# Layer-1 gate chunk and start of sparse attention: last gate tile moved to a free score-side area, last selection step and first output-weight loads rescheduled

A Trainium2 kernel in raw Bass, reviewed for correctness before it was run.

## The reference

~~~python
import jax, jax.numpy as jnp
from jax import lax
import numpy as np
D_MODEL = 1024
BATCH = 1
SEQ = 1024
DEPTH = 2
N_MIXERS = 2
PLE_DIM = 256
ROPE_THETA = 10000.0
NORM_EPS = 1e-6
Q_BLOCK = 128
MLA_HEADS = 8
MLA_Q_RANK = 256
MLA_KV_RANK = 256
MLA_NOPE_DIM = 128
MLA_ROPE_DIM = 64
MLA_V_DIM = 128
MLA_WIDTH = MLA_HEADS * MLA_V_DIM
MLA_SPLITS = [MLA_Q_RANK, MLA_Q_RANK + MLA_KV_RANK, MLA_Q_RANK + MLA_KV_RANK + MLA_ROPE_DIM]
MLA_IN = MLA_Q_RANK + MLA_KV_RANK + MLA_ROPE_DIM + MLA_WIDTH
DSA_HEADS = 8
DSA_KV_HEADS = 2
DSA_HEAD_DIM = 128
DSA_WIDTH = DSA_HEADS * DSA_HEAD_DIM
IDX_HEADS = 8
IDX_DIM = 64
TOPK_MAX = 256
DSA_SIZES = [DSA_WIDTH, DSA_KV_HEADS * DSA_HEAD_DIM, DSA_KV_HEADS * DSA_HEAD_DIM,
             IDX_HEADS * IDX_DIM, IDX_DIM, IDX_HEADS, DSA_WIDTH]
DSA_SPLITS = [int(v) for v in np.cumsum(DSA_SIZES)[:-1]]
DSA_IN = int(sum(DSA_SIZES))
N_MLA_LAYERS = (DEPTH + 1) // 2
N_DSA_LAYERS = DEPTH // 2
kernel_name = "hybrid_mla_dsa_gated_ple"
def rmsnorm(x, g):
    xf = x.astype(jnp.float32)
    y = xf * lax.rsqrt(jnp.mean(xf * xf, axis=-1, keepdims=True) + NORM_EPS)
    return (y * g.astype(jnp.float32)).astype(x.dtype)
def rope(x, pos):
    d = x.shape[-1]
    half = d // 2
    inv = 1.0 / (ROPE_THETA ** (jnp.arange(half, dtype=jnp.float32) / half))
    ang = pos.astype(jnp.float32)[..., None] * inv
    ang = ang.reshape(ang.shape[:2] + (1,) * (x.ndim - 3) + (half,))
    cos, sin = jnp.cos(ang), jnp.sin(ang)
    xf = x.astype(jnp.float32)
    x1, x2 = xf[..., :half], xf[..., half:]
    return jnp.concatenate([x1 * cos - x2 * sin, x2 * cos + x1 * sin], axis=-1).astype(x.dtype)
def sweep_query_blocks(fn, batch, seq):
    out = lax.map(fn, jnp.arange(seq // Q_BLOCK))
    out = jnp.moveaxis(out, 0, 1)
    return out.reshape((batch, seq) + out.shape[3:])
def mla_attention(q_lat, q_pe, c_kv, k_pe):
    B, S = c_kv.shape[:2]
    scale = (MLA_NOPE_DIM + MLA_ROPE_DIM) ** -0.5
    key_pos = jnp.arange(S)
    def block(i):
        start = i * Q_BLOCK
        ql = lax.dynamic_slice_in_dim(q_lat, start, Q_BLOCK, axis=1)
        qp = lax.dynamic_slice_in_dim(q_pe, start, Q_BLOCK, axis=1)
        s = (jnp.einsum('bqhc,bkc->bhqk', ql, c_kv)
             + jnp.einsum('bqhr,bkr->bhqk', qp, k_pe)).astype(jnp.float32) * scale
        qpos = start + jnp.arange(Q_BLOCK)
        causal = key_pos[None, :] <= qpos[:, None]
        s = jnp.where(causal[None, None], s, -jnp.inf)
        pr = jax.nn.softmax(s, axis=-1).astype(c_kv.dtype)
        return jnp.einsum('bhqk,bkc->bqhc', pr, c_kv)
    return sweep_query_blocks(block, B, S)
def mla_branch(h, pos, w_in, q_norm, kv_norm, w_uq, w_uk, w_uv, w_out):
    B, S, _ = h.shape
    c_q, c_kv, k_pe, z = jnp.split(h @ w_in, MLA_SPLITS, axis=-1)
    c_q = rmsnorm(c_q, q_norm)
    c_kv = rmsnorm(c_kv, kv_norm)
    q = (c_q @ w_uq).reshape(B, S, MLA_HEADS, MLA_NOPE_DIM + MLA_ROPE_DIM)
    q_nope, q_pe = q[..., :MLA_NOPE_DIM], q[..., MLA_NOPE_DIM:]
    q_pe = rope(q_pe, pos)
    k_pe = rope(k_pe, pos)
    q_lat = jnp.einsum('bshn,chn->bshc', q_nope, w_uk)
    o_lat = mla_attention(q_lat, q_pe, c_kv, k_pe)
    o = jnp.einsum('bshc,chv->bshv', o_lat, w_uv).reshape(B, S, MLA_WIDTH)
    return (o * jax.nn.silu(z)) @ w_out
def dsa_attention(q, k, v, q_idx, k_idx, w_idx, top_k):
    B, S = k.shape[:2]
    G = DSA_KV_HEADS
    R = DSA_HEADS // DSA_KV_HEADS
    scale = DSA_HEAD_DIM ** -0.5
    key_pos = jnp.arange(S)
    gather = jax.vmap(lambda a, ix: a[ix])
    def block(i):
        start = i * Q_BLOCK
        qpos = start + jnp.arange(Q_BLOCK)
        causal = key_pos[None, :] <= qpos[:, None]
        qi = lax.dynamic_slice_in_dim(q_idx, start, Q_BLOCK, axis=1)
        wi = lax.dynamic_slice_in_dim(w_idx, start, Q_BLOCK, axis=1).astype(jnp.float32)
        logits = jnp.einsum('bqhd,bkd->bqhk', qi, k_idx).astype(jnp.float32) * (IDX_DIM ** -0.5)
        score = jnp.einsum('bqhk,bqh->bqk', jax.nn.relu(logits), wi * (IDX_HEADS ** -0.5))
        score = jnp.where(causal[None], score, -jnp.inf)
        _, idx = lax.top_k(score, top_k)
        valid = idx <= qpos[None, :, None]
        k_sel = gather(k, idx)
        v_sel = gather(v, idx)
        qb = lax.dynamic_slice_in_dim(q, start, Q_BLOCK, axis=1).reshape(B, Q_BLOCK, G, R, DSA_HEAD_DIM)
        s = jnp.einsum('bqgrd,bqkgd->bqgrk', qb, k_sel).astype(jnp.float32) * scale
        s = jnp.where(valid[:, :, None, None, :], s, -jnp.inf)
        pr = jax.nn.softmax(s, axis=-1).astype(v.dtype)
        o = jnp.einsum('bqgrk,bqkgd->bqgrd', pr, v_sel)
        return o.reshape(B, Q_BLOCK, DSA_HEADS, DSA_HEAD_DIM)
    return sweep_query_blocks(block, B, S)
def dsa_branch(h, pos, w_in, w_out):
    B, S, _ = h.shape
    q, k, v, qi, ki, wi, z = jnp.split(h @ w_in, DSA_SPLITS, axis=-1)
    q = rope(q.reshape(B, S, DSA_HEADS, DSA_HEAD_DIM), pos)
    k = rope(k.reshape(B, S, DSA_KV_HEADS, DSA_HEAD_DIM), pos)
    v = v.reshape(B, S, DSA_KV_HEADS, DSA_HEAD_DIM)
    qi = rope(qi.reshape(B, S, IDX_HEADS, IDX_DIM), pos)
    ki = rope(ki, pos)
    top_k = min(TOPK_MAX, S // 4)
    o = dsa_attention(q, k, v, qi, ki, wi, top_k).reshape(B, S, DSA_WIDTH)
    return (o * jax.nn.silu(z)) @ w_out
def setup_inputs(seed: int = 0) -> dict:
    key = jax.random.key(seed)
    ks = jax.random.split(key, 20)
    def w(k, shape, fan_in):
        return jax.random.normal(k, shape, jnp.float32) * (fan_in ** -0.5)
    def gain(k, shape):
        return 1.0 + 0.02 * jax.random.normal(k, shape, jnp.float32)
    x = jax.random.normal(ks[0], (BATCH, SEQ, D_MODEL), jnp.float32)
    p = jax.random.normal(ks[1], (DEPTH, BATCH, SEQ, PLE_DIM), jnp.float32)
    offset = jax.random.randint(ks[2], (BATCH, 1), 0, 1024, dtype=jnp.int32)
    positions = jnp.arange(SEQ, dtype=jnp.int32)[None, :] + offset
    return {
        "x": x,
        "p": p,
        "positions": positions,
        "norm_in": gain(ks[3], (DEPTH, D_MODEL)),
        "mla_w_in": w(ks[4], (N_MLA_LAYERS, D_MODEL, MLA_IN), D_MODEL),
        "mla_q_norm": gain(ks[5], (N_MLA_LAYERS, MLA_Q_RANK)),
        "mla_kv_norm": gain(ks[6], (N_MLA_LAYERS, MLA_KV_RANK)),
        "mla_w_uq": w(ks[7], (N_MLA_LAYERS, MLA_Q_RANK, MLA_HEADS * (MLA_NOPE_DIM + MLA_ROPE_DIM)), MLA_Q_RANK),
        "mla_w_uk": w(ks[8], (N_MLA_LAYERS, MLA_KV_RANK, MLA_HEADS, MLA_NOPE_DIM), MLA_KV_RANK),
        "mla_w_uv": w(ks[9], (N_MLA_LAYERS, MLA_KV_RANK, MLA_HEADS, MLA_V_DIM), MLA_KV_RANK),
        "mla_w_out": w(ks[10], (N_MLA_LAYERS, MLA_WIDTH, D_MODEL), MLA_WIDTH),
        "dsa_w_in": w(ks[11], (N_DSA_LAYERS, D_MODEL, DSA_IN), D_MODEL),
        "dsa_w_out": w(ks[12], (N_DSA_LAYERS, DSA_WIDTH, D_MODEL), DSA_WIDTH),
        "ple_w_proj": w(ks[13], (DEPTH, PLE_DIM, D_MODEL), PLE_DIM),
        "ple_norm": gain(ks[14], (DEPTH, D_MODEL)),
        "ple_w_gate": w(ks[15], (DEPTH, D_MODEL, D_MODEL), D_MODEL),
        "final_norm": gain(ks[16], (D_MODEL,)),
    }
def reference(x, p, positions, norm_in, mla_w_in, mla_q_norm, mla_kv_norm, mla_w_uq,
              mla_w_uk, mla_w_uv, mla_w_out, dsa_w_in, dsa_w_out, ple_w_proj,
              ple_norm, ple_w_gate, final_norm):
    for i in range(DEPTH):
        h = rmsnorm(x, norm_in[i])
        j = i // N_MIXERS
        if i % N_MIXERS == 0:
            y = mla_branch(h, positions, mla_w_in[j], mla_q_norm[j], mla_kv_norm[j],
                           mla_w_uq[j], mla_w_uk[j], mla_w_uv[j], mla_w_out[j])
        else:
            y = dsa_branch(h, positions, dsa_w_in[j], dsa_w_out[j])
        x = x + y
        gate = jax.nn.sigmoid(rmsnorm(x, ple_norm[i]) @ ple_w_gate[i])
        x = x + (p[i] @ ple_w_proj[i]) * gate
    return rmsnorm(x, final_norm)
_drawn_inputs = setup_inputs
def setup_inputs(seed=0):
    import zlib
    import numpy as np
    out = dict(_drawn_inputs(seed))
    spreads = {}
    factors = {'norm_in': 8.0,
     'mla_q_norm': 8.0,
     'mla_kv_norm': 8.0,
     'ple_norm': 78.048,
     'final_norm': 23.399}
    for name, (base, spread) in spreads.items():
        noise = np.random.default_rng([zlib.crc32(name.encode()), seed]).standard_normal(out[name].shape)
        drawn = base * np.exp(spread * noise) if base else spread * noise
        out[name] = __import__('jax').numpy.asarray(drawn.astype(out[name].dtype))
    for name, factor in factors.items():
        out[name] = (out[name] * factor).astype(out[name].dtype)
    return out
~~~

## The kernel before

This version passed the check below.

Parts that the change does not touch are left out, as marked.

~~~python
from contextlib import ExitStack
import numpy as np
import concourse.bass as bass
from concourse import mybir
ALU = mybir.AluOpType
ACT = mybir.ActivationFunctionType
F32 = mybir.dt.float32
F32R = mybir.dt.float32r
U32 = mybir.dt.uint32
I32 = mybir.dt.int32
AX_X = mybir.AxisListType.X
P = 128
S = 1024
D = 1024
T = S // P
KD = D // P
CW = 512
HEADS = 8
RANK = 256
NOPE, ROPE_D = 128, 64
MLA_SCALE = float(np.float32((NOPE + ROPE_D) ** -0.5))
HD = 128
DSA_SCALE = float(np.float32(HD ** -0.5))
KV_HEADS = 2
GROUP = HEADS // KV_HEADS
IDX_HEADS, IDX_DIM = 8, 64
IDX_SCALE = float(IDX_DIM ** -0.5)
W_IDX_SCALE = float(np.float32(IDX_HEADS ** -0.5))
TOPK = 256
FULL = TOPK // P
PLE = 256
EPS = 1e-6
NEG = -3.0e38
HALF = HD // 2
NFREQ = HALF
SCORE_AT = [P * t * (t + 1) // 2 for t in range(T + 1)]
SPREAD = T - FULL
SEARCH = [3, 4, 6, 2, 5, 7]
ACT_TILES = [2, 5, 7]
SELECT = [6, 4, 7, 3, 5, 2]
TWO_PI = 2 * np.pi
RAW_SLOTS = 3
WARM = 22
OG_EARLY = {0: {0: [5, 6, 7], 1: [5, 6, 7], 2: [5, 6]}, 1: {t: [3, 4, 5] for t in range(3)}}
FIRST_AT = {3: 0, 4: 1, 5: 2, 6: 3, 7: 4}
# ... lines 46 to 50 left out
SMALL = 2
SEQ = {
# ... lines 53 to 62 left out
RES = ["ring0", "ring1", "headW"]
CHUNKS = [(lay, i) + c for lay in (0, 1) for i, c in enumerate(SEQ[lay])]
DMA_SEMS = (["raw_ld%d" % i for i in range(RAW_SLOTS)] + ["first_ld%d" % i for i in FIRST_AT.values()] +
# ... lines 66 to 68 left out
PLAIN_SEMS = ["a_full", "b_full", "hi", "lo", "sq", "rstd", "xn", "w", "zs", "rot_in", "rot",
# ... lines 70 to 76 left out
def plan():
# ... lines 78 to 81 left out
    granules = [0]
    def add(kind, incs=None, ring=None, jobs=0, freed=None, wide=False, **kw):
        s = Step()
        s.kind, s.before = kind, dict(now)
# ... lines 86 to 130 left out
    def ahead(chunk, job):
        for d in ([0, 1] if job == 0 else [job + 1] if job + 1 < KD else []):
            w(chunk, d)
    def small_piece(kind, res, k, **kw):
        g = granules[0]
        granules[0] += 1
# ... lines 137 to 139 left out
        return s.after["w"]
    def small_w(kind, res, pieces=2, **kw):
        return [small_piece(kind, res, k, **kw) for k in range(pieces)]
    lo_at = {}
    def norm_a(t, slot, ready, gain):
# ... lines 145 to 149 left out
    def gain(which):
        return add("gain", {"gain": 1}, which=which, reader=read_by.get("G"))
    def split4(src, slot, ready, cols=CW, **kw):
        return add("split4", {"b_full": 1, "hi": 1, "lo": 1}, ring="B", jobs=1, freed=["lo"],
                   src=src, slot=slot, ready=ready, cols=cols, **kw)
    def chunk_of(lay, i):
        return next(c for c in CHUNKS if c[:2] == (lay, i))
    def next_chunk(lay, i):
        at = [c[:2] for c in CHUNKS].index((lay, i)) + 1
        return CHUNKS[at] if at < len(CHUNKS) else None
    def wo_head(lay, i, t):
        c = chunk_of(lay, i)
        s = add("wo_head", ring="A", jobs=1, freed=["xadd"], buf=c[6], t=t, ready=early_lo[t],
                heads=OG_EARLY[lay][t], w_ready=[w_after[(lay, i, d)] for d in range(KD)])
# ... lines 164 to 168 left out
    early_lo, wo_banks = {}, {}
    def proj(lay, i, job, freed, incs, **kw):
        c = chunk_of(lay, i)
        half = {"z": job // 4, "kpe": job, "kiwi": job}.get(c[2])
        tiles = [job] if half is None else range(4 * half, 4 * half + 4)
        if "parts" not in kw:
            kw["parts"] = None
        begun = kw.get("begun")
        s = add("proj", dict(incs, a_full=1), ring=kw.pop("ring", "A"), jobs=0 if begun is not None else 1, freed=freed,
                lay=lay, chunk=i, name=c[2], cols=c[5],
                buf=c[6], job=job, half=half, w_ready=[w_after[(lay, i, d)] for d in range(KD)],
                act=max(lo_at[("act", t)] for t in tiles), **kw)
        if begun is not None:
            s.banks, s.free = [begun], [[]]
        read_by[RES[c[6]]] = ("a_full", s.after["a_full"])
        return s
    add("start", {"x_ld0": 1, "consts": 1})
    def x_split(half, d):
        s = add("x_split", {"x_ld%d" % (half * KD + d): 1, "hi": 1, "lo": 1}, half=half, d=d)
        x_parts[half].append(s.after["lo"])
        for t in range(4 * half, 4 * half + 4):
            lo_at[("act", t)] = s.after["lo"]
    def x_square(half, d):
        add("x_square", {"xsq": 1, "xacc": 1 if d else 0}, half=half, d=d)
    x_parts = [[], []]
    def z_chunk(lay, i, base, prefetch=True, extra=None):
        for job in range(8):
            if prefetch:
                ahead(next_chunk(lay, i), job)
            slot = job % 2
            if lay == 0:
                proj(lay, i, job, ["zr"], {"zr": 1, "zs": 1, "z_st%d" % slot: 1}, slot=slot, base=base)
            else:
                proj(lay, i, job, ["zs"], {"zs": 1, "z_st%d" % slot: 1}, slot=slot, base=base,
                     ring="B" if base and job == 7 else "A")
            if extra:
                extra(8 * (base // CW) + job)
    def rope_job(lay, i, job, slot, extra_inc=None, **kw):
        inc = {"rot_in": 1, "rot": 1}
        inc.update(extra_inc or {})
        return proj(lay, i, job, ["rot"], inc, slot=slot, **kw)
    def key_job(lay, i, job):
        return proj(lay, i, job, ["fk"], {"fk": 1}, slot=job)
    def key_back(lay, job, fk, **kw):
        incs = {"b_full": 1, "rot_in": 1, "rot": 1}
        if lay == 1:
            incs["widx"] = 1
        return add("key_back", incs, ring="B", jobs=1, freed=["rot"], lay=lay, job=job, fk=fk, **kw)
    def key_split(lay, job, rot):
        return split4("p1" if lay == 0 else "t2", job, ("rot", rot), dest="kpeT", j=job).after["lo"]
    first = chunk_of(0, 0)
    for d in range(KD):
        x_split(0, d)
        w(first, d)
        if d:
            x_square(0, d - 1)
    x_square(0, KD - 1)
    def tok(half):
        return add("tok", {"b_full": 1, "tok_ms": 1, "tok_rs": 1}, ring="B", jobs=1, freed=["tok_ms"], half=half,
                   acc=(half + 1) * (KD - 1))
    def c_job(t, **kw):
        return proj(0, 0, t, ["xn"], {"sq": 2, "rstd": 1, "xn": 1}, slot=t % 4,
                    rows_free=x_parts[1][t if t >= 2 else t + 2], **kw)
    for d in range(KD):
        x_split(1, d)
# ... lines 234 to 309 left out
    def c_split(t):
        lo_at["cT"] = lo_at["cT%d" % t] = split4("xr", 0, ("xn", latent_rows), dest="cT", t=t).after["lo"]
    def pe_job(t):
        s = add("pe_proj", {"b_full": 1}, ring="B", jobs=1, freed=["rot"], t=t,
# ... lines 314 to 317 left out
    def pe_turn(t):
        pe_rot[t] = add("pe_turn", {"rot_in": 1, "rot": 1}, t=t, bank=pe_full[t][0], full=pe_full[t][1],
                        stack_read=stack_read.get(t - 2, latent_read)).after["rot"]
    def pe_split(t):
        s = add("pe_split", {"b_full": 2, "hi": 2, "lo": 2, "pe_st%d" % (t % 2): 1}, ring="B", jobs=2, freed=["lo"],
                t=t, rot=pe_rot[t])
        stack_read[t] = s.after["hi"]
    def pe_load(h):
        return add("pe_load", {"pe_ld%d" % (h % 2): 1}, h=h, stored=(now["pe_st0"], now["pe_st1"]),
                   reader=now["a_full"]).after["pe_ld%d" % (h % 2)]
    pe_w = []
    z_chunk(0, 2, 0, extra=z0_extra)
    z_chunk(0, 3, CW, prefetch=False, extra=z0_extra)
    att = {"n": 0}
    order = [6, 7, 0, 1, 4, 5, 2, 3]
    def s_step(lay, h, qb, q_ready, first=False, z_done=False):
        n = att["n"]
        att["n"] += 1
        s = add("S", {"a_full": 1, "nb": 1}, ring="A", jobs=1, freed=["nb"], wide=True,
                lay=lay, h=h, qb=qb, ps=n % 3, first=first, z_done=z_done, q_ready=q_ready, pe_ld=pe_at[h] if lay == 0 else 0)
        return dict(lay=lay, ps=n % 3, qb=qb, bank=s.banks[0], nb=s.after["nb"])
    def e_step(args):
        return add("E", {"ex": 1, "pn": 1}, **args).after["pn"]
    def t_step(lay, h, qb, pn, ps):
        jobs = qb // 4 + 1
        s = add("T", {"b_full": jobs, "hi": jobs, "lo": jobs}, ring="B", jobs=jobs, freed=["lo"],
                lay=lay, qb=qb, pn=pn, ps=ps, pbuf=order.index(qb) // 2 % 2)
        return s.after["lo"]
    def pv_step(lay, h, g, pt_ready, v_ready, z_ld):
        s = add("PV", {"b_full": 1, "og": 1}, ring="B", jobs=1, freed=["og"], lay=lay, h=h, g=g,
                pbuf=order.index(2 * g) // 2 % 2, ready=max(pt_ready, v_ready), z_ld=z_ld)
        read_by["G"] = ("og", s.after["og"])
        return s
    def first_half(h):
        hproj(h, ["q"], 1)
        return hproj(h, ["k", "k"])
    def hproj(h, names, first=0):
        for j, name in enumerate(names, first):
            s = add("hproj", {"b_full": 1, "hi": 1, "lo": 1}, ring="B", jobs=1, freed=["lo"], h=h, name=name, j=j,
                    w_ready=head_w[{"q": 0, "k": 1, "v": 2}[name]], c_ready=lo_at["cT"])
# ... lines 358 to 360 left out
    def z_load(lay, h):
        s = add("z_load", {"z_ld": 1}, lay=lay, h=h, reader=read_by.get("G"),
                stored=(now["z_st0"], now["z_st1"]))
        return s.after["z_ld"]
    pe_at = {h: pe_load(h) for h in range(2)}
# ... lines 366 to 369 left out
    def first_rows(h, i):
        ps = att["n"] % 3
        pn[i] = (e_step(s_step(0, h, order[i], max(qk_ready, lo_at["kpeT"]))), ps)
    first_rows(0, 0)
    hproj(0, ["v", "v"], 0)
    first_rows(0, 1)
    v_ready = hproj(0, ["v", "v"], 2)
    qk_ready = q_low
    for h in range(HEADS):
        zl = z_load(0, h)
        more = h + 1 < HEADS
        lo = {}
        for i, qb in enumerate(order):
            if i >= 2:
                ps = att["n"] % 3
                args = s_step(0, h, qb, max(qk_ready, lo_at["kpeT"]))
                lo[i - 2] = t_step(0, h, order[i - 2], *pn[i - 2])
                pn[i] = (e_step(args), ps)
# ... lines 388 to 505 left out
    last_rows = tail(0, 4, "in1", ("lo", now["lo"]))
    def idx_scores(t, q_ready):
        keys = (t + 1) * P
        for h in range(0, IDX_HEADS, 2):
# ... lines 510 to 539 left out
    read_by["G"] = ("sc", now["sc"])
    bits = [31 - i for i in range(32)]
    def search_begin():
        if bits:
            first = not now["cand"]
            st = add("bit", {"cand": 1 if first else 0, "tally": len(ACT_TILES)}, bit=bits.pop(0), first=first)
            for b in (6, 7):
                bank_free[b] = bank_free[b] + [("tally", st.after["tally"])]
# ... lines 548 to 554 left out
    for i, name in ((2, "kv"), (3, "q"), (4, "q")):
        for t in range(T):
# ... lines 557 to 561 left out
            st = search_begin() if name == "q" else None
            rope_job(1, i, t, slot, extra_inc=inc, base=(i - 3) * CW, st_before=now["st%d" % slot])
            n += 1
            if name == "q":
                search_end(st)
            else:
                search()
    q_stored = (now["st0"], now["st1"])
    def t2_load(what, i, reader):
        return add("t2_load", {"t2_ld": 1}, what=what, i=i, reader=reader, stored=q_stored).after["t2_ld"]
    def q_prep(h, ld):
        s = None
        for j in range(2):
            s = split4("t2", 0, ("t2_ld", ld), dest="qT", slot2=h % 2, j=j)
        return s.after["lo"], ("b_full", s.after["b_full"])
    first_q = {}
    after_bits = [("last_step", {"thr": 1}, {})]
    after_bits += [("sel", {"found": 1, "sgn": 1}, {"t": t, "side_free": max(0, j - 1)}) for j, t in enumerate(SELECT)]
    k_ready, v_ready, early = {}, {}, []
    def v_prep(g, ld, act_free):
        s = add("v_split", {"hi": 1, "lo": 1}, g=g, ld=ld, act_free=act_free)
        v_ready[g] = s.after["lo"]
        return ("lo", s.after["lo"])
    def z_extra(k):
        search()
        if k == 10:
            first_q["ready"], rd = q_prep(0, ld)
            first_q["v_ld"] = t2_load("v", 0, rd)
        if k == 12:
            for j in range(2):
                k_ready[0] = split4("p1", 0, ("k0_ld", k0.after["k0_ld"]), dest="kT", g=0, j=j).after["lo"]
        if k == 13:
            first_q["next"] = t2_load("q", 1, v_prep(0, first_q["v_ld"], now["a_full"]))
        if not bits and k >= 8 and after_bits:
            kind, incs, kw = after_bits.pop(0)
            add(kind, incs, **kw)
        if k == 14:
            for qb in order[:2]:
                add("mask_first", None, t=qb)
            for qb in order[:2]:
                ps = att["n"] % 3
                early.append((0, qb, e_step(s_step(1, 0, qb, max(first_q["ready"], k_ready[0]), first=True)), ps))
    ld = t2_load("q", 0, ("b_full", now["b_full"]))
    k0 = add("k0_load", {"k0_ld": 1}, stored=q_stored)
    add("silu_room", {}, rot=now["rot"])
    z_chunk(1, 5, 0, extra=z_extra)
    z_chunk(1, 6, CW, prefetch=False, extra=z_extra)
    while after_bits:
        kind, incs, kw = after_bits.pop(0)
        add(kind, incs, **kw)
    read_by["G"] = ("found", now["found"])
    act_free = now["a_full"]
    ld = first_q["next"]
    waiting = list(early)
    ready_pv = []
    def outputs():
        hh, g, lo = ready_pv.pop(0)
        pv_step(1, hh, g, lo, v_ready[hh // GROUP], zl[hh])
        if g == order[-1] // 2 and hh + 1 < HEADS:
            zl[hh + 1] = z_load(1, hh + 1)
    def transposes():
        hh, qq, pn, ps = waiting.pop(0)
        lo = t_step(1, hh, qq, pn, ps)
        if qq % 2:
            ready_pv.append((hh, qq // 2, lo))
    zl = {0: z_load(1, 0)}
    q_at = {0: first_q["ready"]}
    for h in range(HEADS):
        if h and h + 1 < HEADS:
            ld = t2_load("q", h + 1, rd)
        for i, qb in enumerate(order):
            if h == 0 and i >= 2:
                for t in (qb, order[i - 6]) if i >= 6 else (qb,):
                    add("mask", None, t=t, a_full=act_free, first=i == 2)
            pv = bool(ready_pv) and i % 2 == 1
            if h or i >= 2:
                ps = att["n"] % 3
                args = s_step(1, h, qb, max(q_at[h], k_ready[h // GROUP]), z_done=h == 0 and i == 2)
                if len(waiting) > 1:
                    transposes()
                waiting.append((h, qb, e_step(args), ps))
            if pv:
                outputs()
            if i == 2:
                w(chunk_of(1, 7), h)
            if i == 3 and h + 1 < HEADS:
                q_at[h + 1], rd = q_prep(h + 1, ld)
                if h in (0, 1):
                    ld2 = t2_load("kv"[h], 1, rd)
            if i == 6 and h == 0:
                for j in range(2):
                    s = split4("t2", 0, ("t2_ld", ld2), dest="kT", g=1, j=j)
                k_ready[1] = s.after["lo"]
                rd = ("b_full", s.after["b_full"])
            if i == 6 and h == 1:
                rd = v_prep(1, ld2, act_free)
    read_by["ring1"] = ("nb", now["nb"])
    read_by["headW"] = read_by["kpe"] = ("a_full", now["a_full"])
    for t in range(3):
        og_early(1, t)
# ... lines 662 to 670 left out
def build(nc, x, x_t, in_cols, p, positions, norm_in, w_in0, q_norm, kv_norm, w_uq, w_uk, w_uv, w_out0, w_in1, w_out1,
# ... lines 672 to 677 left out
    with ExitStack() as ctx:
        def sb(name, cols, dt=F32):
            return ctx.enter_context(nc.sbuf_tensor(name, [P, cols], dt))
# ... lines 681 to 686 left out
        gcol = sb("gcol", KD)
        xr = sb("xr", T * D)
        raw = sb("raw", RAW_SLOTS * CW)
        p0 = sb("p0", 1024)
        p1 = sb("p1", 1024)
        cs = sb("cs", 1024)
        t2 = sb("t2", 1024)
        gz = sb("gz", 1024)
        ident = sb("ident", P)
        tri = sb("tri", P)
# ... lines 697 to 701 left out
        psum = ctx.enter_context(nc.psum_tensor("psum", [P, 8 * CW], F32))
        sem = {n: ctx.enter_context(nc.semaphore(n)) for n in DMA_SEMS + PLAIN_SEMS}
        z_dram = [nc.dram_tensor("z_scratch%d" % l, [D, S], F32, kind="Internal").ap() for l in range(2)]
        x2_dram = nc.dram_tensor("x2_scratch", [S, D], F32, kind="Internal").ap()
        q_dram = nc.dram_tensor("q_scratch", [S, D], F32, kind="Internal").ap()
        kv_dram = nc.dram_tensor("kv_scratch", [S, CW], F32, kind="Internal").ap()
        pe_dram = nc.dram_tensor("pe_scratch", [P, HEADS, S], F32, kind="Internal").ap()
        cs_dram = nc.dram_tensor("cs_scratch", [P, 1024], F32, kind="Internal").ap()
# ... lines 710 to 733 left out
        def landing(g):
            if g in FIRST_AT:
                at = FIRST_AT[g] + 1 if FIRST_AT[g] == 4 else FIRST_AT[g]
                return (cs, gz, t2)[at // 2][:, at % 2 * CW:(at % 2 + 1) * CW]
            return raw[:, g % RAW_SLOTS * CW:(g % RAW_SLOTS + 1) * CW]
        def x_at(d, half):
            return xr[:, d * S + half * CW:d * S + (half + 1) * CW]
        def sq_acc(half):
            return p0[:, half * CW:(half + 1) * CW]
        def sq_slot(half, d):
            k = half * (KD - 1) + d - 1
            return p1[:, k % 2 * CW:(k % 2 + 1) * CW]
        def rs_row(half):
            return xr[:, half * D + CW:(half + 1) * D]
        def w_at(part, buf, d, c0, n):
            if buf == SMALL:
# ... lines 750 to 770 left out
            return act[part][:, 6 * S:8 * S].rearrange("p (a b) -> p a b", b=S)[:, :, g * CW:(g + 1) * CW]
        def mask_first(t):
            return xr[:, 36 * P:36 * P + 7 * P] if t == 6 else xr[:, 43 * P:51 * P]
        def qT1(part, slot, c0, n):
            return (kpe, head_w)[slot][part][:, c0:c0 + n]
        def mask_at(t):
            if t < T - 1:
                return ring[0][:, KD * CW + SCORE_AT[t]:KD * CW + SCORE_AT[t + 1]]
            return ring[1][:, KD * CW:KD * CW + S]
        def qi_at(t, h):
            return head_w[t % 2][:, h * P:(h + 1) * P]
        def relu_slot(k, n):
            if n > CW:
                return (gz, t2)[k % 2][:, 0:n]
            return (gz, t2)[k // 2 % 2][:, k % 2 * CW:k % 2 * CW + n]
        def side_at(t):
            at = 51 * P if t >= 5 else 59 * P
            return xr[:, at:at + (t + 1) * P]
        def score_at(t, c0=0, n=None):
            n = (t + 1) * P - c0 if n is None else n
            return xr[:, SCORE_AT[t] + c0:SCORE_AT[t] + c0 + n]
        def small_dest(s, part):
            k = s.n["piece"]
            w = head_w[part]
            if s.kind == "pe_w":
                return [(w[:, k * CW:(k + 1) * CW], 0, CW)]
            if s.kind == "ple_w":
                return [((head_w if s.n["res"] == "headW" else kpe)[part][:, k * CW:(k + 1) * CW], 0, CW)]
            if k == 0:
                return [(w[:, 0:256], 0, 256)]
            if k == 1:
# ... lines 802 to 819 left out
        def _(sp):
            for s in steps:
                k, n = s.kind, s.n
                if k == "start":
                    sp.dma_start(gcol[:], in_cols).then_inc(sem["x_ld0"], 16)
# ... lines 825 to 846 left out
                elif k in ("w", "w_first", "head_w", "ple_w", "pe_w"):
# ... lines 848 to 859 left out
                    elif k == "pe_w":
                        r = n["piece"]
                        sp.dma_start(dst.rearrange("p (h c) -> p h c", h=HEADS),
                                     w_uq[r * P:(r + 1) * P, :].rearrange("p (h c) -> p h c", h=HEADS)[:, :, NOPE:]
                                     ).then_inc(ld, 16)
                    elif n["piece"] == 0:
# ... lines 866 to 876 left out
                elif k == "gain":
                    sp.wait_ge(sem[n["reader"][0]], n["reader"][1])
                    sp.dma_start(gz[:], gains[n["which"]].partition_broadcast(P)).then_inc(sem["gain"], 16)
                elif k == "tables":
                    sp.wait_ge(sem["trig"], s.after["trig"])
                    sp.dma_start(cs_dram, cs[:]).then_inc(sem["cs_st"], 16)
                elif k == "cs_load":
                    sp.wait_ge(sem["b_full"], n["pn"])
                    sp.wait_ge(sem["cs_st"], 16)
                    sp.dma_start(cs[:], cs_dram).then_inc(sem["cs_ld"], 16)
                elif k == "proj" and n["name"] == "z":
                    sp.wait_ge(sem["zs"], s.after["zs"])
                    f = n["base"] + (n["job"] % 4) * P
                    half = n["job"] // 4
                    sp.dma_start(z_dram[n["lay"]][f:f + P, half * CW:(half + 1) * CW],
                                 (gz, p0)[n["lay"]][:, n["slot"] * CW:(n["slot"] + 1) * CW]).then_inc(sem["z_st%d" % n["slot"]], 16)
                elif k == "proj" and n["name"] in ("q", "kv"):
                    sp.wait_ge(sem["rot"], s.after["rot"])
                    if n["name"] == "kv":
                        sp.wait_ge(sem["vcopy"], s.after["vcopy"])
                    t = n["job"]
                    dst = (kv_dram[t * P:(t + 1) * P, :] if n["name"] == "kv"
                           else q_dram[t * P:(t + 1) * P, n["base"]:n["base"] + CW])
                    sp.dma_start(dst, p1[:, n["slot"] * CW:(n["slot"] + 1) * CW]).then_inc(sem["st%d" % n["slot"]], 16)
                elif k == "z_load":
                    sp.wait_ge(sem[n["reader"][0]], n["reader"][1])
                    sp.wait_ge(sem["z_st0"], n["stored"][0])
                    sp.wait_ge(sem["z_st1"], n["stored"][1])
                    h = n["h"]
                    sp.dma_start(gz[:], z_dram[n["lay"]][h * P:(h + 1) * P, :]).then_inc(sem["z_ld"], 16)
                elif k == "xin":
                    sp.wait_ge(sem["b_full"], n["rows_free"])
                    if n["wait_add"] is not None:
                        sp.wait_ge(sem["xadd"], n["wait_add"])
                    if n["lay"] == 1:
# ... lines 912 to 922 left out
                elif k == "save_x":
                    sp.wait_ge(sem["xadd"], n["ready"])
                    t = n["t"]
                    sp.dma_start(x2_dram[t * P:(t + 1) * P, :], xr[:, t * D:(t + 1) * D]).then_inc(sem["x2_st"], 16)
                elif k == "t2_load":
                    sp.wait_ge(sem[n["reader"][0]], n["reader"][1])
# ... lines 929 to 941 left out
                elif k == "store_out":
                    sp.wait_ge(sem["fin"], n["fin"])
                    t = n["t"]
                    sp.dma_start(out[t * P:(t + 1) * P, :], xr[:, t * D:(t + 1) * D]).then_inc(sem["out_st"], 16)
            sp.wait_ge(sem["out_st"], total["out_st"])
        @block.gpsimd
# ... lines 948 to 1018 left out
        def _(act_e):
# ... lines 1020 to 1022 left out
            for s in steps:
# ... lines 1024 to 1091 left out
                elif k == "sel":
                    t = n["t"]
                    i = SEARCH.index(t)
                    act_e.wait_ge(sem["thr"], 1)
                    if n["side_free"]:
                        act_e.wait_ge(sem["found"], n["side_free"])
                    nc.scalar.activation(side_at(t), score_at(t), ACT.Sign, bias=u_cand.bitcast(F32)[:, i:i + 1],
                                         scale=-1.0, accum_out=cnt[:, i:i + 1]).then_inc(sem["sgn"], 1)
                elif k == "proj":
                    name, b = n["name"], s.banks[0]
                    if name == "z":
                        slot = n["slot"]
                        if n["lay"] == 0:
                            at = gz[:, slot * CW:(slot + 1) * CW]
                            act_e.wait_ge(sem["zr"], s.after["zr"])
                            nc.scalar.activation(at, at, ACT.Silu).then_inc(sem["zs"], 1)
                        else:
                            act_e.wait_ge(sem["a_full"], s.after["a_full"])
                            if s.before["z_st%d" % slot]:
                                act_e.wait_ge(sem["z_st%d" % slot], s.before["z_st%d" % slot])
                            nc.scalar.activation(p0[:, slot * CW:(slot + 1) * CW], bank(b),
                                                 ACT.Silu).then_inc(sem["zs"], 1)
                    elif name == "kiwi":
                        act_e.wait_ge(sem["a_full"], s.after["a_full"])
                        act_e.wait_ge(sem["xn"], s.before["xn"])
                        nc.scalar.activation(gz[:, n["slot"] * CW:(n["slot"] + 1) * CW], bank(b),
                                             ACT.Copy).then_inc(sem["fk"], 1)
                    elif name == "c":
                        t = n["job"]
                        act_e.wait_ge(sem["a_full"], s.after["a_full"])
                        act_e.wait_ge(sem["tok_rs"], 1 + t // 4)
                        act_e.wait_ge(sem["lo"], n["rows_free"])
                        if t in (2, 3):
                            act_e.wait_ge(sem["sq"], 2 * (t - 1))
                        for r in range(2):
                            c = (t if t >= 2 else t + 2) * D + CW + r * RANK
                            nc.scalar.activation(xr[:, c:c + RANK], bank(b)[:, r * RANK:(r + 1) * RANK], ACT.Square,
                                                 scale=rs[:, t:t + 1],
                                                 accum_out=lat_ms[:, 2 * n["slot"] + r:2 * n["slot"] + r + 1]).then_inc(sem["sq"], 1)
# ... lines 1131 to 1186 left out
        def _(dve):
# ... lines 1188 to 1215 left out
            for s in steps:
# ... lines 1217 to 1252 left out
                elif k == "final":
# ... lines 1254 to 1256 left out
                    rw = xr[:, t * D:(t + 1) * D]
                    nc.vector.scalar_tensor_tensor(rw, rw, rs[:, t:t + 1], gz[:], ALU.mult, ALU.mult).then_inc(sem["fin"], 1)
                elif k == "norm_b":
                    t = n["t"]
# ... lines 1261 to 1300 left out
                elif k == "proj":
                    name, b = n["name"], s.banks[0]
                    if name == "z" and n["lay"] == 0:
                        slot = n["slot"]
                        dve.wait_ge(sem["a_full"], s.after["a_full"])
                        if s.before["z_st%d" % slot]:
                            dve.wait_ge(sem["z_st%d" % slot], s.before["z_st%d" % slot])
                        nc.vector.tensor_tensor(gz[:, slot * CW:(slot + 1) * CW], bank(b), rs_row(n["half"]),
                                                ALU.mult).then_inc(sem["zr"], 1)
# ... lines 1310 to 1367 left out
                elif k == "pp":
# ... lines 1369 to 1373 left out
                    c = n["t"] * D + n["j"] * CW
                    nc.vector.tensor_tensor(xr[:, c:c + CW], xr[:, c:c + CW], st, ALU.add).then_inc(sem["xadd"], 1)
                elif k == "p_split":
                    split_lo(s, 0, p_t[1][:], t2[:, n["slot"] * PLE:(n["slot"] + 1) * PLE], p_t[0][:])
# ... lines 1378 to 1462 left out
                elif k == "sel":
                    t = n["t"]
                    i, keys = SEARCH.index(t), (t + 1) * P
                    thr = u_cand.bitcast(F32)[:, i:i + 1]
                    eq, order = gz[:, 0:keys], cs[:, 0:keys]
                    if s.before["found"]:
                        dve.wait_ge(sem["found"], s.before["found"])
                    linked(nc.vector.tensor_scalar(eq, score_at(t), thr, None, ALU.is_equal))
                    linked(nc.vector.tensor_tensor_scan(order, eq, eq, float(2 * keys - 4 * TOPK), ALU.add, ALU.add))
# ... lines 1472 to 1474 left out
                    nc.vector.scalar_tensor_tensor(score_at(t), order, need[:, i:i + 1], side_at(t), ALU.is_le,
                                                   ALU.is_gt).then_inc(sem["found"], 1)
                elif k == "mask_first":
                    t = n["t"]
                    dve.wait_ge(sem["found"], s.before["found"])
                    linked(nc.vector.tensor_scalar(mask_first(t), score_at(t), -1.0, -NEG, ALU.add, ALU.mult))
                elif k == "mask":
                    t = n["t"]
                    dve.wait_ge(sem["found"], s.before["found"])
                    if n["first"]:
                        dve.wait_ge(sem["a_full"], n["a_full"])
                    if t < FULL:
                        if t:
                            nc.vector.memset(mask_at(t)[:, 0:t * P].bitcast(F32), 0.0)
                        linked(nc.vector.tensor_copy(mask_at(t)[:, t * P:(t + 1) * P], tri[:]))
                    else:
                        linked(nc.vector.tensor_scalar(mask_at(t), score_at(t), -1.0, -NEG, ALU.add, ALU.mult))
                elif k == "S":
                    ps, keys = n["ps"], (n["qb"] + 1) * P
                    dve.wait_ge(sem["a_full"], s.after["a_full"])
                    src = bank(s.banks[0], keys)
                    if n["lay"] == 0:
                        dve.wait_ge(sem["strip"], 1)
                        if ps == 2:
                            dve.wait_ge(sem["cs_st"], 16)
                        nc.vector.tensor_tensor_reduce(rows[ps][:, 0:keys], src, t2[:, S - keys:S], -1.0, 3.4e38,
                                                       ALU.add, ALU.min, nb[:, ps:ps + 1]).then_inc(sem["nb"], 1)
                    else:
                        if n["z_done"]:
                            dve.wait_ge(sem["z_st0"], s.before["z_st0"])
                            dve.wait_ge(sem["z_st1"], s.before["z_st1"])
                        mask = mask_first(n["qb"]) if n["first"] else mask_at(n["qb"]).bitcast(F32)
                        nc.vector.tensor_tensor_reduce(rows[ps][:, 0:keys], src, mask,
                                                       -DSA_SCALE, 3.4e38, ALU.add, ALU.min,
                                                       nb[:, ps:ps + 1]).then_inc(sem["nb"], 1)
                elif k == "T":
                    for j, b in enumerate(s.banks):
                        kts = min(4, n["qb"] + 1 - 4 * j)
                        parts = [pt_tiles(part, n["pbuf"], n["qb"], 4 * j, kts) for part in range(2)]
                        split_lo(s, j, parts[1], in4(bank(b, kts * P)), parts[0])
                elif k == "PV":
                    h, g = n["h"], n["g"]
                    dve.wait_ge(sem["b_full"], s.after["b_full"])
                    dve.wait_ge(sem["z_ld"], n["z_ld"])
                    dst = xr[:].rearrange("p (t c) -> p t c", c=D)[:, 2 * g:2 * g + 2, h * P:(h + 1) * P]
                    nc.vector.tensor_tensor(dst, in4(bank(s.banks[0], 256)), in4(gz[:, g * 256:(g + 1) * 256]),
                                            ALU.mult).then_inc(sem["og"], 1)
                elif k == "og_split":
                    t = n["t"]
                    for i, run in enumerate(OG_RUNS(n["heads"])):
                        a, b = run[0], run[-1] + 1
                        dve.wait_ge(sem["hi"], s.before["hi"] + i + 1)
                        nc.vector.tensor_tensor(act_tile(1, t)[:, a:b], in4(xr[:, t * D + a * P:t * D + b * P]),
                                                act_tile(0, t)[:, a:b].bitcast(F32), ALU.subtract).then_inc(sem["lo"], 1)
                elif k == "v_split":
# ... lines 1530 to 1533 left out
        def _(pe):
            def product(dst, lhs, rhs, start, stop):
                nc.tensor.matmul(dst, lhs(1), rhs(0), start=start, stop=False)
                nc.tensor.matmul(dst, lhs(0), rhs(1), start=False, stop=False)
                return nc.tensor.matmul(dst, lhs(0), rhs(0), start=False, stop=stop)
            def bank_free(s, j=0):
                for name, v in s.free[j]:
# ... lines 1541 to 1553 left out
            for s in steps:
                k, n = s.kind, s.n
                if k == "rb":
                    pe.wait_ge(sem["dg_lo"], 1)
# ... lines 1558 to 1700 left out
                elif k == "idx":
                    t = n["t"]
                    pe.wait_ge(sem["lo"], n["q_ready"])
                    bank_free(s, 0)
                    bank_free(s, 1)
# ... lines 1706 to 1714 left out
                elif k == "S":
                    lay, qb = n["lay"], n["qb"]
                    pe.wait_ge(sem["lo"], n["q_ready"])
                    bank_free(s)
                    keys = (qb + 1) * P
# ... lines 1720 to 1756 left out
NAMES = ["x", "p", "positions", "norm_in", "mla_w_in", "mla_q_norm", "mla_kv_norm", "mla_w_uq", "mla_w_uk",
         "mla_w_uv", "mla_w_out", "dsa_w_in", "dsa_w_out", "ple_w_proj", "ple_norm", "ple_w_gate", "final_norm"]
def kernel(**inputs):
# ... lines 1760 to 1768 left out
    h = {n: nc.dram_tensor("in_" + n, a.shape, mybir.dt.from_np(a.dtype), kind="ExternalInput").ap()
         for n, a in arrays.items()}
    out = nc.dram_tensor("out", (1, S, D), F32, kind="ExternalOutput").ap()
# ... lines 1772 to 1779 left out
~~~

## The change

The change shortens the hand-over from the layer-1 gate projections to sparse attention. The last gate tile goes to the side area of `xr` instead of `p0`, so its Silu need not wait for an earlier store. The first attention row block that uses `p0` then waits only for the gate stores that really used `p0`. The last selection (tile 2) is issued after the first two score blocks, so that those start sooner, and two pieces of the output weights are loaded during the gate chunk.

~~~diff
--- before.py
+++ after.py
@@ -190,8 +190,9 @@
             lo_at[("act", t)] = s.after["lo"]
     def x_square(half, d):
         add("x_square", {"xsq": 1, "xacc": 1 if d else 0}, half=half, d=d)
     x_parts = [[], []]
+    gate_free = {}
     def z_chunk(lay, i, base, prefetch=True, extra=None):
         for job in range(8):
             if prefetch:
                 ahead(next_chunk(lay, i), job)
@@ -199,9 +200,10 @@
             if lay == 0:
                 proj(lay, i, job, ["zr"], {"zr": 1, "zs": 1, "z_st%d" % slot: 1}, slot=slot, base=base)
             else:
                 proj(lay, i, job, ["zs"], {"zs": 1, "z_st%d" % slot: 1}, slot=slot, base=base,
-                     ring="B" if base and job == 7 else "A")
+                     side_read=now["found"], ring="B" if base and job == 7 else "A")
+                gate_free[slot] = now["z_st%d" % slot]
             if extra:
                 extra(8 * (base // CW) + job)
     def rope_job(lay, i, job, slot, extra_inc=None, **kw):
         inc = {"rot_in": 1, "rot": 1}
@@ -329,9 +331,9 @@
     z_chunk(0, 2, 0, extra=z0_extra)
     z_chunk(0, 3, CW, prefetch=False, extra=z0_extra)
     att = {"n": 0}
     order = [6, 7, 0, 1, 4, 5, 2, 3]
-    def s_step(lay, h, qb, q_ready, first=False, z_done=False):
+    def s_step(lay, h, qb, q_ready, first=False, z_done=None):
         n = att["n"]
         att["n"] += 1
         s = add("S", {"a_full": 1, "nb": 1}, ring="A", jobs=1, freed=["nb"], wide=True,
                 lay=lay, h=h, qb=qb, ps=n % 3, first=first, z_done=z_done, q_ready=q_ready, pe_ld=pe_at[h] if lay == 0 else 0)
@@ -576,9 +578,9 @@
         return s.after["lo"], ("b_full", s.after["b_full"])
     first_q = {}
     after_bits = [("last_step", {"thr": 1}, {})]
     after_bits += [("sel", {"found": 1, "sgn": 1}, {"t": t, "side_free": max(0, j - 1)}) for j, t in enumerate(SELECT)]
-    k_ready, v_ready, early = {}, {}, []
+    k_ready, v_ready, early, p0_stored = {}, {}, [], []
     def v_prep(g, ld, act_free):
         s = add("v_split", {"hi": 1, "lo": 1}, g=g, ld=ld, act_free=act_free)
         v_ready[g] = s.after["lo"]
         return ("lo", s.after["lo"])
@@ -591,17 +593,22 @@
             for j in range(2):
                 k_ready[0] = split4("p1", 0, ("k0_ld", k0.after["k0_ld"]), dest="kT", g=0, j=j).after["lo"]
         if k == 13:
             first_q["next"] = t2_load("q", 1, v_prep(0, first_q["v_ld"], now["a_full"]))
-        if not bits and k >= 8 and after_bits:
+        if k in (9, 11):
+            w(chunk_of(1, 7), k // 2 - 4)
+        if not bits and 8 <= k < 14 and after_bits:
             kind, incs, kw = after_bits.pop(0)
             add(kind, incs, **kw)
         if k == 14:
             for qb in order[:2]:
                 add("mask_first", None, t=qb)
             for qb in order[:2]:
                 ps = att["n"] % 3
                 early.append((0, qb, e_step(s_step(1, 0, qb, max(first_q["ready"], k_ready[0]), first=True)), ps))
+            kind, incs, kw = after_bits.pop(0)
+            add(kind, incs, **kw)
+            p0_stored.extend(gate_free[j] for j in range(2))
     ld = t2_load("q", 0, ("b_full", now["b_full"]))
     k0 = add("k0_load", {"k0_ld": 1}, stored=q_stored)
     add("silu_room", {}, rot=now["rot"])
     z_chunk(1, 5, 0, extra=z_extra)
@@ -635,16 +642,16 @@
                     add("mask", None, t=t, a_full=act_free, first=i == 2)
             pv = bool(ready_pv) and i % 2 == 1
             if h or i >= 2:
                 ps = att["n"] % 3
-                args = s_step(1, h, qb, max(q_at[h], k_ready[h // GROUP]), z_done=h == 0 and i == 2)
+                args = s_step(1, h, qb, max(q_at[h], k_ready[h // GROUP]), z_done=p0_stored if h == 0 and i == 2 else None)
                 if len(waiting) > 1:
                     transposes()
                 waiting.append((h, qb, e_step(args), ps))
             if pv:
                 outputs()
-            if i == 2:
-                w(chunk_of(1, 7), h)
+            if i == 2 and h + 2 < HEADS:
+                w(chunk_of(1, 7), h + 2)
             if i == 3 and h + 1 < HEADS:
                 q_at[h + 1], rd = q_prep(h + 1, ld)
                 if h in (0, 1):
                     ld2 = t2_load("kv"[h], 1, rd)
@@ -782,8 +789,12 @@
         def relu_slot(k, n):
             if n > CW:
                 return (gz, t2)[k % 2][:, 0:n]
             return (gz, t2)[k // 2 % 2][:, k % 2 * CW:k % 2 * CW + n]
+        def gate_rows(s):
+            if s.n["lay"] == 1 and s.n["base"] and s.n["job"] == 7:
+                return xr[:, 59 * P:63 * P]
+            return (gz, p0)[s.n["lay"]][:, s.n["slot"] * CW:(s.n["slot"] + 1) * CW]
         def side_at(t):
             at = 51 * P if t >= 5 else 59 * P
             return xr[:, at:at + (t + 1) * P]
         def score_at(t, c0=0, n=None):
@@ -888,9 +899,9 @@
                     sp.wait_ge(sem["zs"], s.after["zs"])
                     f = n["base"] + (n["job"] % 4) * P
                     half = n["job"] // 4
                     sp.dma_start(z_dram[n["lay"]][f:f + P, half * CW:(half + 1) * CW],
-                                 (gz, p0)[n["lay"]][:, n["slot"] * CW:(n["slot"] + 1) * CW]).then_inc(sem["z_st%d" % n["slot"]], 16)
+                                 gate_rows(s)).then_inc(sem["z_st%d" % n["slot"]], 16)
                 elif k == "proj" and n["name"] in ("q", "kv"):
                     sp.wait_ge(sem["rot"], s.after["rot"])
                     if n["name"] == "kv":
                         sp.wait_ge(sem["vcopy"], s.after["vcopy"])
@@ -1106,12 +1117,13 @@
                             act_e.wait_ge(sem["zr"], s.after["zr"])
                             nc.scalar.activation(at, at, ACT.Silu).then_inc(sem["zs"], 1)
                         else:
                             act_e.wait_ge(sem["a_full"], s.after["a_full"])
-                            if s.before["z_st%d" % slot]:
+                            if n["base"] and n["job"] == 7:
+                                act_e.wait_ge(sem["found"], n["side_read"])
+                            elif s.before["z_st%d" % slot]:
                                 act_e.wait_ge(sem["z_st%d" % slot], s.before["z_st%d" % slot])
-                            nc.scalar.activation(p0[:, slot * CW:(slot + 1) * CW], bank(b),
-                                                 ACT.Silu).then_inc(sem["zs"], 1)
+                            nc.scalar.activation(gate_rows(s), bank(b), ACT.Silu).then_inc(sem["zs"], 1)
                     elif name == "kiwi":
                         act_e.wait_ge(sem["a_full"], s.after["a_full"])
                         act_e.wait_ge(sem["xn"], s.before["xn"])
                         nc.scalar.activation(gz[:, n["slot"] * CW:(n["slot"] + 1) * CW], bank(b),
@@ -1500,10 +1512,10 @@
                         nc.vector.tensor_tensor_reduce(rows[ps][:, 0:keys], src, t2[:, S - keys:S], -1.0, 3.4e38,
                                                        ALU.add, ALU.min, nb[:, ps:ps + 1]).then_inc(sem["nb"], 1)
                     else:
                         if n["z_done"]:
-                            dve.wait_ge(sem["z_st0"], s.before["z_st0"])
-                            dve.wait_ge(sem["z_st1"], s.before["z_st1"])
+                            dve.wait_ge(sem["z_st0"], n["z_done"][0])
+                            dve.wait_ge(sem["z_st1"], n["z_done"][1])
                         mask = mask_first(n["qb"]) if n["first"] else mask_at(n["qb"]).bitcast(F32)
                         nc.vector.tensor_tensor_reduce(rows[ps][:, 0:keys], src, mask,
                                                        -DSA_SCALE, 3.4e38, ALU.add, ALU.min,
                                                        nb[:, ps:ps + 1]).then_inc(sem["nb"], 1)
~~~

## The check

The check is the build for the chip, then a run in the instruction-level simulator with its race detector on. The run must end, and the outputs must be finite and agree with the reference within bounds. The ways it can end:

A. it passes
B. a data race: two accesses to the same memory (SBUF, PSUM or DRAM) that nothing orders, a PSUM bank conflict among them
C. a semaphore race: a wait that different increments can meet, or an increment or clear that is not ordered with a wait and can change what the wait sees
D. deadlock or hang: instructions wait on each other for ever, whether the build finds the cycle, the simulator stops, or the run times out
E. NaN or inf turns up in an output or on the way
F. wrong values: finite, but they differ from the reference by more than the check allows
G. a read of memory that was never written or still holds another tile's data, or an access out of bounds
H. the build refuses the kernel: no space, an operand or instruction that the hardware rules do not allow, or a check of the builder such as low-precision accumulation
I. the chip stops the program with an error

## The review, before the run

**Step order.** The kv and q chunks take 24 of the 32 search bits and `z_extra(0..7)` takes the other 8. `after_bits` then empties as `last_step` at k=8 and `sel` for tiles 6, 4, 7, 3, 5 at k=9..13. The new unconditional pop at k=14 finds exactly one entry, `sel` t=2. It now comes after `mask_first` 6 and 7 and after S/E for query blocks 6 and 7. Before the change it came ahead of them.

**`cs` (least trust).** `sel` on the vector engine uses `eq, order = gz[:, 0:keys], cs[:, 0:keys]`. For t=2, keys = 384, so the scan writes `cs[:, 0:384]`.

The attention rows rotate over three buffers by `n % 3`. `rows` is not shown, but its members follow from the code:
- Layer 0 guards `ps == 2` with `dve.wait_ge(sem["cs_st"], 16)`, the wait for `cs` to be saved, so `rows[2]` is `cs`.
- Layer 0 issues 8 × 8 = 64 S steps, so the early layer-1 steps have n = 64 and 65, giving ps = 1 and 2.
- The third has n = 66, ps = 0. It carries `z_done`, the wait for the gate stores out of `p0`.

So early S for block 7 writes 1024 columns of `cs`. These stay live through E and until T transposes them, which is emitted at i=3 of head 0.

The moved `sel` t=2 lands inside that lifetime. Before the scan it waits for `found >= 5`, and nothing there waits for `ex`, `pn` or the b_full of T(7). After S(7) raises `nb`, the scalar engine's exponential may work on `cs` while the vector engine scans into it. The `sgn` wait does not help, since the scan precedes it.

If E's normalisation runs on the vector engine, the scan follows it. The transpose on the tensor engine waits for `pn`, which is raised before the scan, so that read is still unordered with the write. Only a ring B bank wait on a later `lo` or `zs` could order it by accident. In that case block 7 of head 0 would transpose scan integers near -256 instead of probabilities. The old order ran this scan before S(7) on the same engine.

**Gate tile in `xr[:, 59*P:63*P]`.** It overlaps `side_at(4)`, `side_at(3)` and `side_at(2)`. `side_read` at job 7 is 6, so Silu waits for all six selections. `mask_first` ends at 51P and scores end at 36P. PV later writes 59P and up, but through `z_ld`, whose load waits for both final `z_st` values. Safe.

**`z_done`.** At k=14 `gate_free` holds the stores of jobs 6 and 5, the last two that used `p0`. The buffer is right. The semaphore is weaker: job 7 no longer waits for `z_st1`, so its store may be in flight with job 5's on the same semaphore. The Trainium skill's "DMA: Bandwidth & Descriptors" warns that increments of two such transfers can mix. The vector engine's wait for job 5's value is thus a second suspicion, reached only after `sel` t=2.

**`mask_first`.** It now waits for `found >= 5`; tiles 6 and 7 are the first and third selections. Safe.

**`side_free`.** The t=2 Sign waits for `found >= 4`, which covers `side_at(3)`. Safe.

**Early weight loads.** k=9 and 11 give d = 0 and 1, and the loop gives 2..7, so each piece is loaded once. The masks sit in the half of the rings released later as `ring1`, so chunk 7 should reuse chunk 5's half, whose last read was at k=7. The body of `w` is not shown; it appears safe.

**Deadlock.** Silu of job 7 waits for `found` 6, whose Sign is earlier on the scalar engine and whose vector work does not need job 7. No cycle.

**Shapes and build.** `gate_rows` gives 512 columns in both branches. No new operand form.

A 0.03, B 0.80, C 0.06, D 0.01, E 0.01, F 0.07, G 0.01, H 0.01, I 0.00

Forecast: B

## The result

The version failed with a data race.

~~~text
RaceCondition: Single-core race (core 0)
WRITE(cs) without proper synchronization with prior op WRITE(cs) which is Activation instruction #605, but this WRITE is only synchronized with Activation instructions through #603.
Prior Instruction I-3778 : ACT Activation wait:S[nb]>=66 out=[dt.float32@cs_set:[[1024, 128], [1, 1024]], dt.float32@small_set+56:[[128, 128], [1, 1]]] in=[dt.float32@cs_set:[[1024, 128], [1, 1024]], dt.float32@small_set+53:[[128, 128], [1, 1]], -1, 0] func=ActivationFunctionType.Exp  update:S[ex]++1
Current Instruction I-6628 : DVE TensorScalarPtr wait:S[dve_chain]>=221 out=[dt.float32@cs_set:[[1024, 128], [1, 384]]] in=[dt.float32@gz_set:[[1024, 128], [1, 384]], -256, dt.float32@gz_set:[[1024, 128], [1, 384]]] op0=AluOpType.add reverse0=False op1=AluOpType.add reverse1=False apply_transpose=False is_tensor_scalar_addr=False is_scalar_tensor_tensor=True is_tensor_tensor_scan=True negate_second_output=False  update:S[dve_chain]++1
~~~

## The repair

A later version passed the same check. Against the failing version:

~~~diff
--- before.py
+++ after.py
@@ -1470,19 +1470,19 @@
                     linked(nc.vector.tensor_tensor(u_minus, u_minus, u_bits, ALU.bitwise_xor))
                     linked(nc.vector.tensor_tensor(u_minus, u_minus, u_inc, ALU.bitwise_and))
                     linked(nc.vector.tensor_tensor(u_bits, u_bits, u_minus, ALU.bitwise_xor))
                     nc.vector.tensor_tensor(u_cand, u_bits, u_mask, ALU.bitwise_xor).then_inc(sem["thr"], 1)
                     dve.wait_ge(sem["thr"], 1)
                 elif k == "sel":
                     t = n["t"]
                     i, keys = SEARCH.index(t), (t + 1) * P
                     thr = u_cand.bitcast(F32)[:, i:i + 1]
-                    eq, order = gz[:, 0:keys], cs[:, 0:keys]
+                    eq, order = gz[:, 0:keys], (gz[:, CW:CW + keys] if t == FULL else cs[:, 0:keys])
                     if s.before["found"]:
                         dve.wait_ge(sem["found"], s.before["found"])
                     linked(nc.vector.tensor_scalar(eq, score_at(t), thr, None, ALU.is_equal))
                     linked(nc.vector.tensor_tensor_scan(order, eq, eq, float(2 * keys - 4 * TOPK), ALU.add, ALU.add))
                     dve.wait_ge(sem["sgn"], s.after["sgn"])
                     linked(nc.vector.scalar_tensor_tensor(need[:, i:i + 1], order[:, keys - 1:keys], 0.5, cnt[:, i:i + 1],
                                                           ALU.mult, ALU.add))
                     nc.vector.scalar_tensor_tensor(score_at(t), order, need[:, i:i + 1], side_at(t), ALU.is_le,
                                                    ALU.is_gt).then_inc(sem["found"], 1)
~~~

## Why

**The fault.** The change moves one step, `sel` of tile 2, past the first two attention row blocks of layer 1. Its scan still borrows a buffer that one of those blocks now holds.

At k=14 the old condition `if not bits and k >= 8 and after_bits:` popped the last selection before the `if k == 14:` block. The new condition stops at `k < 14`. The pop inside that block comes after the two `s_step`/`e_step` pairs. `SELECT` ends in 2 and five selections were popped at k=9 to 13, so the moved step is tile 2.

**The buffer.** Attention rows rotate by `ps=n % 3`. Layer 0 takes n = 0 to 63. The two early layer-1 steps, query blocks 6 and 7, take n = 64 and 65, so block 7 gets ps = 2. Its S step is the 66th to raise `nb`. The message's prior instruction is an Exp with `wait:S[nb]>=66`, in place over 1024 columns of `cs_set`. So `rows[2]` is `cs`, and it holds block 7.

**The write.** The current instruction is a scan of 384 columns of `cs_set` with initial value -256. With `keys` = 3 · 128 = 384, `float(2 * keys - 4 * TOPK)` is 768 − 1024 = −256. That is tile 2.

**The order of events.**
- On the vector engine, S of block 7 writes `cs` and raises `nb` to 66. It then goes on to `sel`.
- The wait `dve.wait_ge(sem["found"], s.before["found"])` asks for 5, which the earlier selections supply.
- The comparison runs into `gz`, and the scan writes `order`, which is `cs[:, 0:keys]`.
- On the scalar engine, `nb` at 66 releases the Exp that reads and writes the same `cs`.

The scan's only printed wait is `S[dve_chain]>=221`, the vector engine's own chain. The detector finds it ordered after scalar-engine instructions only up to #603, while the Exp is #605. The `sgn` wait stands after the scan.

**The repair.** One line changes: `order` becomes `gz[:, CW:CW + keys]` when `t == FULL`. FULL is 2, so only tile 2 is affected. Its scan now uses gz[512:896], beside `eq` in gz[0:384]. The other five selections keep `cs`, and on the vector engine they come before S of block 7. Layer 1's gate tiles use `p0` or `xr`, not `gz`. The next load into `gz` shown, `z_load(1, 0)`, waits for `found` after all selections.

This cures the fault, because block 7's rows are no longer overwritten. Moving the `sgn` wait ahead of the scan would put the scan after that Exp, since the Sign of tile 2 follows it on the scalar engine. It would still let the scan destroy rows that T has yet to transpose (not run).

**Unrelated lines.** `gate_rows`, `side_read`, `z_done=p0_stored`, `gate_free` and the two early `w` calls are all kept by the version that passed.

**Not settled.** Where E's normalisation runs is not printed, nor is what #603 and #604 are. The run stopped at the first conflict, so it does not show whether T's transpose of block 7 was also unordered with the scan.

## On a chip

It would very likely do harm on a chip. The detector found no order between the Exp and the scan, and the code shown has none; the Trainium skill's "Trainium Architecture — The Big Picture" says engines synchronise only through semaphores; depending on timing, the Exp works on scan counts, the scan overwrites block 7's first 384 columns, or the Exp overwrites `order` and spoils tile 2's selection. No chip run is shown.

## The review in hindsight

The review was right in both the letter and the place. The deciding step was to treat `cs` as one of the rotating row buffers although `rows` is left out. It took this from the layer-0 guard `if ps == 2:` with `cs_st`, and then counted n = 65 to ps = 2 for block 7. The message confirms this with `nb>=66` and an Exp on `cs_set`. The size of the scan, 384 columns, was also worked out beforehand.

It saw correctly that `found >= 5` orders nothing against the Exp, and that the `sgn` wait comes too late.

It left open "If E's normalisation runs on the vector engine, the scan follows it." The message closes that: the vector engine had not synchronised with that Exp when it reached the scan.

Its second suspicion, job 5 and job 7 sharing `z_st1`, was not what stopped this run. The repaired version keeps those lines and passes, so the check does not object to them. Whether the two stores' increments could mix on a chip was not run.

## What to carry to other kernels

When a step is moved later in a schedule, list every scratch buffer that it borrows, not only its inputs and its result, and ask who owns each one at the new place. Buffers that rotate by a counter need that counter worked out across phases: here 64 earlier steps decided that the second early block landed in `cs`. Two steps on one engine may depend on their order for safety, and swapping them can expose another engine that holds the buffer in between.
